# A change to a kernel

A Trainium2 kernel in raw Bass. Each change is traced through the code before it is run; then its result is given, and at the end why.

## The inputs

From the reference program:

~~~python
D_MODEL = 1024
BATCH = 1
SEQ = 256
DEPTH = 2
CHUNK = 64
Q_BLOCK = 128
RMS_EPS = 1e-6
ROPE_THETA = 10000.0
NEG_INF = -1e30
A_HEADS = 16
A_KV_HEADS = 2
A_GROUP = A_HEADS // A_KV_HEADS
A_HEAD_DIM = 64
A_WINDOW = 128
A_WIN_CHUNKS = A_WINDOW // CHUNK
B_HEADS = 8
B_Q_LORA = 384
B_KV_LORA = 256
B_NOPE = 64
B_ROPE = 32
B_V = 64
B_QK = B_NOPE + B_ROPE
D_FF = 4 * D_MODEL
IN_SPLITS = (A_HEADS * A_HEAD_DIM, A_KV_HEADS * A_HEAD_DIM, A_KV_HEADS * A_HEAD_DIM,
             B_Q_LORA, B_KV_LORA + B_ROPE, D_MODEL, D_MODEL)
IN_COLS = sum(IN_SPLITS)
IN_OFFSETS = tuple(int(v) for v in np.cumsum(IN_SPLITS)[:-1])
kernel_name = "hybrid_swa_sink_mla_gated_encoder"
_drawn_inputs = setup_inputs
def setup_inputs(seed: int = 0) -> dict:
    key = jax.random.key(seed)
    ks = jax.random.split(key, 24)
    def w(k, shape, fan_in):
        return jax.random.normal(k, shape, jnp.float32) * fan_in ** -0.5
    def gain(k, n):
        return 1.0 + 0.05 * jax.random.normal(k, (DEPTH, n), jnp.float32)
    x = jax.random.normal(ks[0], (BATCH, SEQ, D_MODEL), jnp.float32)
    positions = jnp.broadcast_to(jnp.arange(SEQ, dtype=jnp.int32)[None, :], (BATCH, SEQ))
    return {
        "x": x,
        "positions": positions,
        "g_mix_pre": gain(ks[1], D_MODEL),
        "g_mix_post": gain(ks[2], D_MODEL),
        "g_mlp_pre": gain(ks[3], D_MODEL),
        "g_mlp_post": gain(ks[4], D_MODEL),
        "w_in": w(ks[5], (DEPTH, D_MODEL, IN_COLS), D_MODEL),
        "b_gate": 0.1 * jax.random.normal(ks[6], (DEPTH, 2, D_MODEL), jnp.float32),
        "sinks": 0.5 * jax.random.normal(ks[7], (DEPTH, A_HEADS), jnp.float32),
        "q_norm": gain(ks[8], B_Q_LORA),
        "kv_norm": gain(ks[9], B_KV_LORA),
        "w_uq": w(ks[10], (DEPTH, B_Q_LORA, B_HEADS * B_QK), B_Q_LORA),
        "w_ukv": w(ks[11], (DEPTH, B_KV_LORA, B_HEADS * (B_NOPE + B_V)), B_KV_LORA),
        "w_oa": w(ks[12], (DEPTH, A_HEADS * A_HEAD_DIM, D_MODEL), A_HEADS * A_HEAD_DIM),
        "w_ob": w(ks[13], (DEPTH, B_HEADS * B_V, D_MODEL), B_HEADS * B_V),
        "w_out": w(ks[14], (DEPTH, D_MODEL, D_MODEL), D_MODEL),
        "w_mlp_in": w(ks[15], (DEPTH, D_MODEL, D_FF), D_MODEL),
        "w_mlp_out": w(ks[16], (DEPTH, D_FF, D_MODEL), D_FF),
    }
def setup_inputs(seed=0):
    import zlib
    import numpy as np
    out = dict(_drawn_inputs(seed))
    spreads = {}
    factors = {'sinks': 8.0}
    for name, (base, spread) in spreads.items():
        noise = np.random.default_rng([zlib.crc32(name.encode()), seed]).standard_normal(out[name].shape)
        drawn = base * np.exp(spread * noise) if base else spread * noise
        out[name] = __import__('jax').numpy.asarray(drawn.astype(out[name].dtype))
    for name, factor in factors.items():
        out[name] = (out[name] * factor).astype(out[name].dtype)
    return out
~~~

## The kernel

This version passes the check below. Parts that the changes do not touch are left out, as marked.

~~~python
from contextlib import ExitStack
import concourse.bass as bass
import numpy as np
from concourse import mybir
F32 = mybir.dt.float32
F32R = mybir.dt.float32r
I32 = mybir.dt.int32
BF16 = mybir.dt.bfloat16
ALU = mybir.AluOpType
ACT = mybir.ActivationFunctionType
AX = mybir.AxisListType.X
P = 128
D = 1024
SEQ = 256
DEPTH = 2
CHUNK = 64
TT = SEQ // P
KD = D // P
# ... lines 19 to 21 left out
AH, AKV, AD = 16, 2, 64
AG = AH // AKV
BH, BQL, BKL, BN, BR, BV = 8, 384, 256, 64, 32, 64
BQK = BN + BR
DFF = 4 * D
COL = 512
# ... lines 28 to 31 left out
SCALE_A = AD ** -0.5
SCALE_B = BQK ** -0.5
NCHUNK = SEQ // CHUNK
BK = BQK + NCHUNK
NPAIR = AG // 2
NGAIN = KD + KD + KQ + KV
G_PRE, G_MLP, G_QN, G_KVN = 0, KD, 2 * KD, 2 * KD + KQ
GAINS = ((G_PRE, KD), (G_MLP, KD), (G_QN, KQ), (G_KVN, KV))
LOADS = (
# ... lines 41 to 44 left out
NL = len(LOADS)
NP = 2 * NL
RAW = 4
RING = 4
# ... lines 49 to 53 left out
def transfers(n):
    upto = sum(KQ if LOADS[m][0] in ("uqp", "uqn") else 1 for m in range(n % RAW, n + 1, RAW))
    return upto, sum(KQ if LOADS[m][0] in ("uqp", "uqn") else 1 for m in range(n % RAW, NL, RAW))
def piece_rows(p):
# ... lines 58 to 80 stand in the diff
    out += [("xm", t, h) for t in range(TT) for h in range(2)]
    out += [("h", t) for t in range(TT)]
    return out
FILLS = fill_order()
NF = len(FILLS)
FILL = {name: i for i, name in enumerate(FILLS)}
# ... lines 87 to 93 left out
SUMS = {n: i for i, n in enumerate((s, t) for s in ("x", "cq", "ckv", "mixpost", "xm", "mlppost") for t in range(TT))}
NSUM = len(SUMS)
SUM_PARTS = [(n, h) for n in SUMS for h in range(2 if n[0] in ("mixpost", "mlppost") else 1)]
NPART = len(SUM_PARTS)
WIDTH = {"x": D, "cq": BQL, "ckv": BKL, "mixpost": D, "xm": D, "mlppost": D}
# ... lines 99 to 101 left out
    def count(self, per_layer, n, per_j=0):
        value = self.l * per_layer + n
        return value if self.j is None else value + self.j * per_j
class Steps:
    def __init__(self, eng, sem, per_layer=0, per_j=0):
        self.eng, self.sem, self.per_layer, self.per_j, self.n, self.pos = eng, sem, per_layer, per_j, 0, None
    def link(self, instruction):
        instruction.then_inc(self.sem, 1)
        self.n += 1
        self.eng.wait_ge(self.sem, self.n if self.pos is None else self.pos.count(self.per_layer, self.n, self.per_j))
def build(nc, x_d, pos_d, g_mix_pre, g_mix_post, g_mlp_pre, g_mlp_post, w_in, b_gate, sinks_d, q_norm,
          kv_norm, w_uq, w_ukv, w_oa, w_ob, w_out, w_mlp_in, w_mlp_out, out_d):
    ctx = ExitStack()
    with ctx:
        def sb(name, shape, dt=F32):
            return ctx.enter_context(nc.sbuf_tensor(name, shape, dt))
        def sem(name):
            return ctx.enter_context(nc.semaphore(name))
        raw = sb("raw", [P, RAW, 4 * COL])
        w_hi = sb("w_hi", [P, RING, 2 * COL], F32R)
        w_lo = sb("w_lo", [P, RING, 2 * COL], F32R)
        s1_both = sb("s1_both", [P, 2, KD, SEQ], F32R)
        s1_hi, s1_lo = s1_both[:, 0], s1_both[:, 1]
        s2_hi = sb("s2_hi", [P, KD, SEQ], F32R)
        s2_lo = sb("s2_lo", [P, KD, SEQ], F32R)
# ... lines 127 to 129 left out
        tok = sb("tok", [P, TT, D])
        gate_a = sb("gate_a", [P, TT, D])
        gate_b = sb("gate_b", [P, TT, D])
# ... lines 133 to 144 stand in the diff
        probsT = sb("probsT", [P, 4, COL])
        neg_m = sb("neg_m", [P, TT * (AH + BH)])
        row_max = sb("row_max", [P, TT * (AH + BH)])
        row_sum = sb("row_sum", [P, TT * (AH + BH)])
        sink_e = sb("sink_e", [P, TT * AH])
        denom = sb("denom", [P, TT * (AH + BH)])
        neg_sink = sb("neg_sink", [P, AKV * NPAIR])
        sink_in = sb("sink_in", [P, AH])
# ... lines 153 to 157 left out
        rstd = sb("rstd", [P, NSUM])
# ... lines 159 to 166 left out
        pos_f = sb("pos_f", [P, TT])
        freq = sb("freq", [P, AD // 2])
        ang, turns = (probsT[:, 3, a * AD:(a + 1) * AD].rearrange("p (t i) -> p t i", t=TT) for a in range(2))
        cost = sb("cost", [P, TT, AD // 2])
        sint = sb("sint", [P, TT, 2, AD // 2])
        acc = [ctx.enter_context(nc.psum_tensor(f"acc{i}", [P, COL], F32)) for i in range(4)]
        sc = [ctx.enter_context(nc.psum_tensor(f"sc{i}", [P, COL], F32)) for i in range(2)]
        tp = [ctx.enter_context(nc.psum_tensor(f"tp{i}", [P, COL], F32)) for i in range(2)]
        raw_full = [sem(f"raw_full{i}") for i in range(RAW)]
        hi_ready = sem("hi_ready")
        lo_ready = sem("lo_ready")
        piece_used = sem("piece_used")
        tile0_done = sem("tile0_done")
        tp_full = sem("tp_full")
# ... lines 181 to 184 left out
        sums_ready = sem("sums_ready")
        rstd_ready = sem("rstd_ready")
# ... lines 187 to 193 stand in the diff
        scores_ready = sem("scores_ready")
        neg_max = sem("neg_max")
        sink_arg = sem("sink_arg")
        sink_exp = sem("sink_exp")
        probs_ready = sem("probs_ready")
        denom_ready = sem("denom_ready")
        denom_inverse = sem("denom_inverse")
        probs_scaled = sem("probs_scaled")
        y_hi = sem("y_hi")
        pv_done = sem("pv_done")
# ... lines 204 to 230 left out
        tables_ready = sem("tables_ready")
        freq_ready = sem("freq_ready")
        angles = sem("angles")
        sines = sem("sines")
# ... lines 235 to 248 left out
        def split_view(buf, p):
            k0, k1 = piece_rows(p)
            return buf[:, p % RING, 0:(k1 - k0) * LOADS[p // 2][2]]
        def stationary(name):
            kind = name[0]
            if kind in ("x", "xm"):
                _, t, h = name
                return s1_hi, s1_lo, 4 * h, 4, t
            if kind == "cq":
                return s2_hi, s2_lo, 0, KQ, name[1]
# ... lines 259 to 265 stand in the diff
            if kind == "h":
                return s2_hi, s2_lo, 0, 4, name[1]
        def bank(name):
            return tp[FILL[name] % 2]
        def bank_done(name):
            return tp_done[FILL[name] % 2]
        def bank_turn(pos, name):
            return pos.count(NF // 2, 1 + FILL[name] // 2 + 1)
        def bank_of_h(buf, b):
            return buf[:, b, 0:COL].rearrange("p (k n) -> p k n", k=2)
        h_banks = sc + tp
# ... lines 277 to 287 stand in the diff
            n = 2 * heads * half
            tmp = scratch[:, 0:n].rearrange("p (h c d) -> p h c d", h=heads, c=2)
# ... lines 290 to 382 left out
        def _(pool):
# ... lines 384 to 431 left out
            def sink_terms(pos, i):
                kind, t, gr, h, n = QUANTA[i]
                c = q_col(i)
                pool.wait_ge(probs_ready, pos.count(NQ, i + 1))
                pool.wait_ge(sink_exp, pos.count(NA, i + 1))
# ... lines 437 to 448 stand in the diff
                steps.per_layer = 31
# ... lines 450 to 452 left out
                if l == 0:
                    pool.wait_ge(rstd_ready, TT)
# ... lines 455 to 459 left out
                for name, c0, N in (("cq", 0, BQL), ("ckv", BQL, BKL)):
                    for t in range(TT):
                        to_rstd(pos, (name, t))
                    for t in range(TT):
                        c = SUMS[(name, t)]
                        pool.wait_ge(rstd_ready, pos.count(NSUM, c + 1))
                        rows = latent[:, t, c0:c0 + N]
                        g.tensor_tensor(rows, rows, rstd[:, c:c + 1].to_broadcast([P, N]), ALU.mult).then_inc(latent_scaled, 1)
# ... lines 468 to 486 stand in the diff
                    kp = latent[:, t, BQL + BKL:BQL + BKL + BR]
                    pool_rope(kp.rearrange("p (h c d) -> p h c d", h=1, c=2), 1, BR // 2, t, 2).then_inc(pool_roped, 1)
                    pool.wait_ge(pool_roped, pos.count(6, 2 * POOL_ROPED["kpe"] + t + 1))
# ... lines 490 to 519 left out
        def _(act):
# ... lines 521 to 532 left out
            def hi(pos, upto):
                while state[0] <= upto:
                    p = state[0]
                    n = p // 2
                    if pos.l == 0 and pos.j is None and p == 0:
                        act.wait_ge(first_loaded, 16)
                    elif p % 2 == 0 or p == 1:
                        loads, in_layer = transfers(n)
                        act.wait_ge(raw_full[n % RAW], pos.count(16 * in_layer, 16 * loads, 16))
                    act.wait_ge(piece_used, pos.count(NP, p + 1, 8))
                    src, high = in_order(p, raw_view(p), split_view(w_hi, p))
                    s.copy(high, src).then_inc(hi_ready, 1)
                    state[0] += 1
            def turned_hi(pos, name):
# ... lines 547 to 560 left out
                if col is None:
                    s.activation(dst, src, ACT.Copy, scale=0.5 if kind == "mix" else 1.0).then_inc(tp_hi, 1)
# ... lines 563 to 565 left out
                ins.then_inc(tp_hi, 1)
# ... lines 567 to 579 stand in the diff
                    for i in range(4):
                        ins = s.copy(qT_b[BN:BQK, i::4, :], b[i * BR:(i + 1) * BR, :].rearrange("p (h n) -> p h n", h=2))
                ins.then_inc(bank_done(name), 1)
# ... lines 583 to 601 left out
            def rs(name):
                c = SUMS[name]
                return rstd[:, c:c + 1]
            def wait_rstd(pos, name):
                act.wait_ge(rstd_ready, pos.count(NSUM, SUMS[name] + 1))
            def used(pos, p, per_j=8):
                act.wait_ge(piece_used, pos.count(NP, RING + p + 1, per_j))
# ... lines 609 to 626 left out
            def h_hi_of(pos, j, k0, p):
                if p is not None:
                    used(pos, p)
                for b in range(2):
                    act.wait_ge(h_ready, pos.count(TT * MJ, TT * j + b + 1, TT))
# ... lines 632 to 644 stand in the diff
            state = [0]
            for l in range(DEPTH):
# ... lines 647 to 670 left out
                for t in range(TT):
# ... lines 672 to 680 left out
                    s.activation(k_a[:, t, :, 0:AD], acc[t][:, 0:AKV * AD].rearrange("p (g d) -> p g d", g=AKV), ACT.Copy,
                                 scale=rs(("x", t))).then_inc(proj_out, 1)
                act.wait_ge(rest_now, 1)
# ... lines 684 to 690 stand in the diff
                for t in range(TT):
                    s.copy(gate_b[:, t, 0:BH * BR], sc[0][:, t * BH * BR:(t + 1) * BH * BR]).then_inc(proj_out, 1)
                hi(pos, 22)
                used(pos, 19)
                for u in range(2):
                    nope_copy(qT_b, 4 * u, acc[u])
# ... lines 697 to 702 stand in the diff
                for c, p in ((0, 25), (1, 27)):
                    hi(pos, p + 3 - c)
                    used(pos, p)
                    nope_copy(kT_b, 4 * c, acc[2 * c])
                    for t in range(TT):
# ... lines 708 to 721 stand in the diff
                            hi(pos, P_STEP + 3 + 2 * r)
# ... lines 723 to 791 left out
        def _(dve):
# ... lines 793 to 831 left out
            def lo(pos, upto):
                while state[0] <= upto:
                    p = state[0]
                    dve.wait_ge(hi_ready, pos.count(NP, p + 1, 8))
                    src, high, low = in_order(p, raw_view(p), split_view(w_hi, p).bitcast(F32), split_view(w_lo, p))
                    v.tensor_tensor(low, src, high, ALU.subtract).then_inc(lo_ready, 1)
                    state[0] += 1
# ... lines 839 to 882 left out
            def turned_copy(pos, name):
                dve.wait_ge(tp_full, pos.count(NF, FILL[name] + 1))
# ... lines 885 to 902 stand in the diff
                n = QUANTA[i][4]
                c = q_col(i)
                if i < NA:
                    dve.wait_ge(denom_ready, pos.count(NA, i + 1))
                else:
                    dve.wait_ge(probs_ready, pos.count(NQ, i + 1))
# ... lines 909 to 914 left out
            def used(pos, p):
                dve.wait_ge(piece_used, pos.count(NP, RING + p + 1))
            def rs(name):
                c = SUMS[name]
                return rstd[:, c:c + 1]
            def wait_rstd(pos, name):
# ... lines 921 to 943 stand in the diff
                    dve.wait_ge(pool_roped, pos.count(6, 6))
# ... lines 945 to 962 left out
            def update_x(pos, name, which, between=None, before=None):
# ... lines 964 to 978 left out
                for c in range(2):
                    cols = slice(c * COL, (c + 1) * COL)
                    v.scalar_tensor_tensor(out=x[:, t, cols], in0=probs[:, c, :], scalar=rs(name), in1=x[:, t, cols],
                                           op0=ALU.mult, op1=ALU.add).then_inc(x_ready[t], 1)
                dve.wait_ge(x_ready[t], pos.count(4, 4 + 2 * which))
            state = [0]
            origin = steps.n
# ... lines 986 to 992 stand in the diff
                    lo(pos, 1)
# ... lines 994 to 1012 left out
                lo(pos, 18)
# ... lines 1014 to 1033 stand in the diff
                        row_maxima(pos, i)
                    for i in quanta_of(r):
                        if i < NA:
# ... lines 1037 to 1046 stand in the diff
                            lo(pos, P_STEP + 3 + 2 * r)
                    if r % 2 == 1 and r < 8:
# ... lines 1049 to 1117 left out
        def _(pe):
# ... lines 1119 to 1131 left out
            def turn(pos, name, blocks):
                b = bank(name)
                pe.wait_ge(bank_done(name), pos.count(NF // 2, FILL[name] // 2 + 1))
                for i, src in reversed(list(enumerate(blocks))):
                    rows = src.free_size()
                    ins = nc.tensor.transpose(b[0:rows, i * P:(i + 1) * P], src, ident[:, :])
                ins.then_inc(tp_full, 1)
            def turned(pos, name):
                pe.wait_ge(bank_done(name), bank_turn(pos, name))
            def product(pos, p, k0, stat, banks, start=False, stop=False, tiles=(0, 1), release=True, mark=None,
                        free=None, between=None):
                a, b = piece_rows(p)
                N = LOADS[p // 2][2]
                h, low = stat
                pe.wait_ge(lo_ready, pos.count(NP, 2 * RAW + p + 1, 8))
                wh = split_view(w_hi, p).rearrange("p (k n) -> p k n", k=b - a)
                wl = split_view(w_lo, p).rearrange("p (k n) -> p k n", k=b - a)
                for t in tiles:
                    if free is not None:
                        free(t)
                    tk = slice(t * P, (t + 1) * P)
                    for k in range(b - a):
                        kk = k0 + a + k
                        if k == 0 and between is not None:
                            between()
                        mm(banks[t][:, 0:N], h[:, kk, tk], wh[:, k, :], start=(start and k == 0), stop=False)
                        mm(banks[t][:, 0:N], h[:, kk, tk], wl[:, k, :], start=False, stop=False)
                        ins = mm(banks[t][:, 0:N], low[:, kk, tk], wh[:, k, :], start=False,
                                 stop=(stop and k == b - a - 1))
                if release:
                    ins.then_inc(piece_used, 1)
                elif mark is not None:
                    ins.then_inc(mark, 1)
# ... lines 1165 to 1170 left out
            def first_product(pos, p0, kind, turned0=False):
                N = LOADS[p0 // 2][2]
# ... lines 1173 to 1203 left out
                for i in range(4):
                    part(1, s1_hi, w_lo, [i])
# ... lines 1206 to 1227 stand in the diff
                pe.wait_ge(lo_ready, pos.count(NP, 2 * RAW + p + 1))
                wh, wl = (split_view(w, p).rearrange("p (k n) -> p k n", k=b - a) for w in (w_hi, w_lo))
# ... lines 1230 to 1240 left out
            def token_piece(pos, p, stat, k0, bank, cols, first, last):
# ... lines 1242 to 1253 left out
                ins.then_inc(piece_used, 1)
            def turn_h0(pos):
# ... lines 1256 to 1306 stand in the diff
                    if yi >= 2:
                        pe.wait_ge(y_out, pos.count(NY, yi - 1))
                y = acc[2 + yi % 2]
                for pair in range(n // 2):
                    cols = slice((h // 2 + pair) * P, (h // 2 + pair + 1) * P)
                    for b in range(w // P):
                        for odd in range(2):
                            a = 2 * pair + odd
                            pt = probsT[:, i % 4, (b * n + a) * P:(b * n + a + 1) * P]
                            vv = v_b[:, b, (h + a) * BV:(h + a + 1) * BV]
                            ins = mm(y[odd * BV:(odd + 1) * BV, cols], vv, pt, start=(b == 0), stop=(b == w // P - 1))
                ins.then_inc(pv_done, 1)
# ... lines 1319 to 1323 left out
            for l in range(DEPTH):
# ... lines 1325 to 1330 left out
                def latent_free(n):
                    return lambda t: pe.wait_ge(latent_out, pos.count(2 * TT, n * TT + t + 1))
                for i, p in enumerate(range(8, 12)):
                    product(pos, p, 4 * (i // 2), s1, pair[0], i == 0, i == 3, free=latent_free(0) if i == 0 else None)
# ... lines 1335 to 1343 stand in the diff
                    token_piece(pos, p, s2, 0, sc[0], lambda w, k: w[:, k, :], p == 16, p == 17)
                for p in (18, 19):
                    turned_piece(pos, p, s2, 0, pair[0], lambda w, k, f: w[:, k, f * P:(f + 1) * P], p == 18, p == 19,
                                 free=projected(pos, "kv"))
                pe.wait_ge(pool_roped, pos.count(6, 2 * POOL_ROPED["kpe"] + 2))
                turn(pos, ("kA",), [k_a[:, t, g, :] for g in range(AKV) for t in range(TT)])
                turn(pos, ("kpe",), [latent[:, t, BQL + BKL:BQL + BKL + BR] for t in range(TT)])
                pe.wait_ge(proj_out, pos.count(10, 2 * PROJ["uqp"] + 2))
# ... lines 1352 to 1358 stand in the diff
                        first, last = p % 2 == 0, p % 2 == 1
                        turned_piece(pos, p, s2, KQ, pair[c][0:1], lambda w, k, f: w[:, k, f * P:(f + 1) * P],
                                     first, last, free=free, release=False)
                        if first:
                            free(1)
                        token_piece(pos, p, s2, KQ, pair[c][1], lambda w, k: w[:, k, 4 * BN:COL], first, last)
# ... lines 1365 to 1384 stand in the diff
                            product(pos, p, 4 * (i % 4 // 2), s2, sc, i % 4 == 0, i % 4 == 3)
# ... lines 1386 to 1392 stand in the diff
                product(pos, 50, 0, yb, pair[0], True, False, free=gate_free(pos, "g3"))
# ... lines 1394 to 1464 left out
def kernel(**inputs):
# ... lines 1466 to 1470 left out
    for name in _INS:
        a = np.ascontiguousarray(inputs[name])
        arrays["in_" + name] = a
        args.append(nc.dram_tensor("in_" + name, a.shape, mybir.dt.from_np(a.dtype), kind="ExternalInput").ap())
# ... lines 1475 to 1478 left out
~~~

## The check

Each version is built for the chip and then run in the instruction-level simulator with its race detector on. The run must end, and the outputs must be finite and agree with the reference within bounds. A version can fail by a data race, a semaphore race, a deadlock, NaN or inf, wrong values, a read of memory that it has not written, or a refusal by the build. The simulator fills memory that was never written with NaN and refuses most reads of bytes that still belong to an earlier tile. The race detector takes semaphore waits and drains, with what follows from them, as order. Queue order serves between TensorE's matmuls and transposes, except in the row-tile case below; on another engine it does not order a compute instruction's write after an earlier compute instruction's read, whatever the distance. It also counts as data races, when nothing orders them, two engines on one PSUM bank and 32-partition quadrant, reads included; two matmuls from different row tiles of one tiling mode into one bank and quadrant; and two Pool instructions in which different Q7 cores both read or both write the same 16 partitions, the cores being counted from each operand's start partition. A wait on an engine's compute instruction covers its earlier compute instructions. Most reads of SBUF or PSUM bytes last written under another tensor's name are refused, padding included.

## Change 1, to the kernel above

~~~diff
--- before.py
+++ after.py
@@ -58,23 +58,23 @@
     nk = LOADS[p // 2][1]
     cut = (nk + 1) // 2
     return (0, cut) if p % 2 == 0 else (cut, nk)
-QUANTA = ([("A", 1, 0, 0, NPAIR), ("A", 0, 0, 0, 8), ("A", 1, 1, NPAIR, NPAIR)]
-          + [("A", c, g, NPAIR * g, NPAIR) for g in range(AKV) for c in (2, 3)]
+QUANTA = ([("A", t, g, odd, 4) for g in range(AKV) for t in range(TT) for odd in range(2)]
           + [("B", 0, 0, h, 4) for h in (0, 4)] + [("B", 1, 0, h, 2) for h in (0, 2, 4, 6)])
 NQ = len(QUANTA)
 NA = sum(q[0] == "A" for q in QUANTA)
 CONST_STEPS = 10
 NROUND = 10
 P_STEP = 28
-YLAST = [1, 2, 4, 6, 8, 12]
+YLAST = [1, 3, 5, 7, 9, 13]
 NY = len(YLAST)
 def quanta_of(r):
-    return [i for i in (2 * r - 1, 2 * r) if 0 <= i < NQ]
+    return [i for i in (2 * r, 2 * r + 1) if 0 <= i < NQ]
 def valued_in(r):
     return quanta_of(r - 2) + quanta_of(r - 1) if r % 2 == 0 else []
 def fill_order():
     out = [("x", t, h) for t in range(TT) for h in range(2)]
-    out += [("cq", 0), ("cq", 1), ("angles",), ("ckv",), ("kA",), ("kpe",), ("qpe",)]
+    out += [("cq", 0), ("cq", 1), ("ckv",), ("kA",), ("kpe",), ("qA", 0, 0), ("qA", 0, 1), ("qpe",)]
+    out += [("qA", 1, 0), ("qA", 1, 1)]
     for r in range(NROUND):
         out += [("P", i) for i in quanta_of(r - 1)]
     out += [("mix", c, t) for c in range(2) for t in range(TT)]
@@ -133,12 +133,13 @@
         relu_h = sb("relu_h", [P, TT, COL])
         latent = sb("latent", [P, TT, BQL + BKL + BR])
         k_a = tok[:, 1, COL:D].rearrange("p (t g c) -> p t g c", t=TT, g=AKV)
-        turned_cs = tok[:, 0, COL:D].rearrange("p (a n) -> p a n", a=2)
         v_ends = sb("v_ends", [P, NCHUNK - 1, AKV, AD])
         v_first = sb("v_first", [P, AKV, 2 * AD])
         v_b = sb("v_b", [P, TT, BH * BV])
-        qT_a = sb("qT_a", [P, AKV, NCHUNK, 2, NPAIR // 2, 2 * CHUNK])
-        kT_a = sb("kT_a", [P, 2, AKV, SEQ])
+        q_a = sb("q_a", [P, TT, COL])
+        q_sin = sb("q_sin", [P, COL])
+        qT_a = sb("qT_a", [P, AKV, NCHUNK, NPAIR, CHUNK])
+        kT_a = sb("kT_a", [P, AKV, SEQ])
         qT_b = sb("qT_b", [BK, BH, SEQ])
         kT_b = sb("kT_b", [BK, BH, SEQ])
         probs = sb("probs", [P, 2, COL])
@@ -187,7 +188,7 @@
         latent_out = sem("latent_out")
         proj_out = sem("proj_out")
         q_multiplied = sem("q_multiplied")
-        angle_rows = sem("angle_rows")
+        q_roped = sem("q_roped")
         pool_roped = sem("pool_roped")
         latent_scaled = sem("latent_scaled")
         k_pe_spread = sem("k_pe_spread")
@@ -259,7 +260,7 @@
             if kind == "y":
                 yi = name[1]
                 if yi < 4:
-                    return s2_hi, s2_lo, 4 * (yi % 2), 4, yi // 2
+                    return s2_hi, s2_lo, 4 * (yi // 2), 4, yi % 2
                 return yb_hi, yb_lo, 0, 4, yi - 4
             if kind == "mix":
                 return s1_hi, s1_lo, 4 * name[1], 4, name[2]
@@ -277,11 +278,32 @@
         first_h_banks = sc + acc[2:4]
         def q_col(i):
             kind, t, g, h, n = QUANTA[i]
-            return t * AKV * NPAIR + h if kind == "A" else TT * AH + t * BH + h
-        scaled_cs = gate_a[:, 0, 0:COL].rearrange("p (a t r i) -> p a t r i", a=2, t=TT, r=4)
-        def quantum_shape(i):
+            return 4 * i if kind == "A" else TT * AH + t * BH + h
+        def chunks_of(t):
+            return (1, 0) if t == 0 else (2, 3)
+        def quantum_parts(i):
             kind, t, g, h, n = QUANTA[i]
-            return n, COL // n
+            if kind == "A" and t == 0:
+                return (0, 2, P), (2, 2, CHUNK)
+            return ((0, n, COL // n),)
+        def quantum_blocks(i):
+            cols, c0 = [], 0
+            for a, n, w in quantum_parts(i):
+                for _ in range(n):
+                    cols.append(slice(c0, c0 + w))
+                    c0 += w
+            return cols
+        def quantum_views(i, bank, stat):
+            c0 = 0
+            for a, n, w in quantum_parts(i):
+                yield bank[:, c0:c0 + n * w].rearrange("p (a w) -> p a w", a=n), stat[:, q_col(i) + a:q_col(i) + a + n]
+                c0 += n * w
+        def by_chunk(stat, i):
+            c = q_col(i)
+            return stat[:, c:c + 4].rearrange("p (c u) -> p c u", c=2)
+        def sinks_of(i):
+            kind, t, g, odd, n = QUANTA[i]
+            return neg_sink[:, 4 * g + 2 * odd:4 * g + 2 * odd + 2].unsqueeze(1).to_broadcast([P, 2, 2])
         def first_of_y(i):
             return next(y for y in range(NY) if i <= YLAST[y])
         def rope(eng, steps, scratch, q, heads, half, t, stride):
@@ -437,12 +459,10 @@
                 g.tensor_tensor(denom[:, c:c + n], row_sum[:, c:c + n], sink_e[:, c:c + n], ALU.add)\
                     .then_inc(denom_ready, 1)
             def scale_probs(pos, i):
-                n, w = quantum_shape(i)
-                c = q_col(i)
                 pool.wait_ge(denom_inverse, pos.count(NQ, i + 1))
-                view = probs[:, i % 2, :].rearrange("p (a w) -> p a w", a=n)
-                g.tensor_tensor(view, view, denom[:, c:c + n].unsqueeze(2).to_broadcast([P, n, w]),
-                                ALU.mult).then_inc(probs_scaled, 1)
+                for view, inverse in quantum_views(i, probs[:, i % 2], denom):
+                    ins = g.tensor_tensor(view, view, inverse.unsqueeze(2).to_broadcast(list(view.shape)), ALU.mult)
+                ins.then_inc(probs_scaled, 1)
             origin = steps.n
             for l in range(DEPTH):
                 pos = Pos(l)
@@ -468,19 +488,11 @@
                 if l == 0:
                     pool.wait_ge(rstd_ready, 3 * TT)
                     tables()
-                pool.wait_ge(rstd_ready, pos.count(NSUM, TT))
-                for t in range(TT):
-                    scale = rstd[:, SUMS[("x", t)]:SUMS[("x", t)] + 1].unsqueeze(2).to_broadcast([P, 4, AD // 2])
-                    for a, table in enumerate((cost[:, t, :], sint[:, t, 1, :])):
-                        ins = g.tensor_tensor(scaled_cs[:, a, t], table.unsqueeze(1).to_broadcast([P, 4, AD // 2]), scale,
-                                              ALU.mult)
-                ins.then_inc(angle_rows, 1)
                 for t in range(TT):
                     pool.wait_ge(proj_out, pos.count(10, 2 * PROJ["kv"] + t + 1))
                     halves = k_a[:, t, :, :].rearrange("p h (u c d) -> p h u c d", u=2, c=2)
                     steps.link(pool_rope(halves[:, :, 0], AKV, AD // 2, t, 1))
-                    g.tensor_copy(halves[:, :, 1, 0], halves[:, :, 0, 1])
-                    g.tensor_scalar(halves[:, :, 1, 1], halves[:, :, 0, 0], -1.0, None, ALU.mult).then_inc(pool_roped, 1)
+                    g.tensor_copy(halves[:, :, 1], halves[:, :, 0]).then_inc(pool_roped, 1)
                     pool.wait_ge(pool_roped, pos.count(6, t + 1))
                 for t in range(TT):
                     pool.wait_ge(latent_out, pos.count(2 * TT, TT + t + 1))
@@ -567,13 +579,11 @@
             def turned_copy(pos, name):
                 act.wait_ge(tp_full, pos.count(NF, FILL[name] + 1))
                 b = bank(name)
-                if name[0] == "angles":
-                    ins = s.copy(turned_cs, b[:, :].rearrange("p (a n) -> p a n", a=2))
+                if name[0] == "qA":
+                    ins = s.copy(qT_a[:, name[1], 2 * name[2]:2 * name[2] + 2].rearrange("p c f q -> p f c q"),
+                                 b[:, :].rearrange("p (f c q) -> p f c q", f=NPAIR, c=2))
                 elif name[0] == "kA":
-                    rows = b[:, :].rearrange("p (g n) -> p g n", g=AKV)
-                    s.copy(kT_a[:, 0], rows)
-                    s.copy(kT_a[0:AD, 1], rows[AD:P])
-                    ins = s.copy(kT_a[AD:P, 1], rows[0:AD])
+                    ins = s.copy(kT_a[:, :, :], b[:, :].rearrange("p (g n) -> p g n", g=AKV))
                 elif name[0] == "kpe":
                     ins = s.copy(kT_b[BN:BQK, 0, :], b[0:BR, 0:SEQ])
                 else:
@@ -632,13 +642,12 @@
                     s.copy(s2_hi[:, k0 + 2 * b:k0 + 2 * b + 2, :], bank_of_h(tok, b)).then_inc(h_hi, 1)
             def exps(pos, i):
                 kind, t, g, h, n = QUANTA[i]
-                n, w = quantum_shape(i)
                 c = q_col(i)
                 act.wait_ge(neg_max, pos.count(NQ, i + 1))
                 if i >= 2:
                     act.wait_ge(tp_full, pos.count(NF, FILL[("P", i - 2)] + 1))
-                for a in range(n):
-                    ins = s.activation(probs[:, i % 2, a * w:(a + 1) * w], sc[i % 2][:, a * w:(a + 1) * w],
+                for a, cols in enumerate(quantum_blocks(i)):
+                    ins = s.activation(probs[:, i % 2, cols], sc[i % 2][:, cols],
                                        ACT.Exp, bias=neg_m[:, c + a:c + a + 1], scale=SCALE_A if kind == "A" else SCALE_B,
                                        accum_out=row_sum[:, c + a:c + a + 1])
                 ins.then_inc(probs_ready, 1)
@@ -684,7 +693,6 @@
                 turned_hi(pos, ("cq", 0))
                 turned_hi(pos, ("cq", 1))
                 hi(pos, 18)
-                turned_copy(pos, ("angles",))
                 turned_hi(pos, ("ckv",))
                 hi(pos, 20)
                 used(pos, 17)
@@ -697,6 +705,9 @@
                 hi(pos, 23)
                 turned_copy(pos, ("kA",))
                 turned_copy(pos, ("kpe",))
+                hi(pos, 24)
+                for t in range(TT):
+                    turned_copy(pos, ("qA", 0, t))
                 hi(pos, 25)
                 turned_copy(pos, ("qpe",))
                 hi(pos, 26)
@@ -708,14 +719,17 @@
                         ins = s.copy(v_b[:, t, 4 * c * BV:4 * (c + 1) * BV], acc[2 * c + 1][:, t * 4 * BV:(t + 1) * 4 * BV])
                     ins.then_inc(proj_out, 1)
                 for r in range(NROUND):
-                    for i in (2 * r - 1, 2 * r):
-                        if 0 <= i < NQ:
+                    for i in (2 * r, 2 * r + 1):
+                        if i < NQ:
                             exps(pos, i)
                         if 0 <= i < NA:
                             c, n = q_col(i), QUANTA[i][4]
                             act.wait_ge(sink_arg, pos.count(NA, i + 1))
                             s.activation(sink_e[:, c:c + n], sink_e[:, c:c + n], ACT.Exp).then_inc(sink_exp, 1)
-                        if i % 2 == 1:
+                        if i == 1:
+                            for t in range(TT):
+                                turned_copy(pos, ("qA", 1, t))
+                        if i % 2 == 0:
                             for yi in range(NY):
                                 if YLAST[yi] in valued_in(r - 1):
                                     y_high(pos, yi)
@@ -885,18 +899,21 @@
                 i = name[1]
                 if i >= 4:
                     dve.wait_ge(pv_done, pos.count(NQ, i - 3))
-                v.tensor_copy(probsT[:, i % 4, :], bank(name)[:, :]).then_inc(bank_done(name), 1)
-            def multiply_q(pos, c, u):
-                src = (acc[2:4], sc)[c][u][:, :].rearrange("p (x c q) -> p x c q", x=2, c=NCHUNK)
-                for odd in range(2):
-                    rows = slice(odd * AD, (odd + 1) * AD)
-                    for a in range(2):
-                        to = slice((a + odd) % 2 * AD, ((a + odd) % 2 + 1) * AD)
-                        table = turned_cs[rows, a].rearrange("p (c q) -> p c q", c=NCHUNK).unsqueeze(1)\
-                            .to_broadcast([AD, 2, NCHUNK, CHUNK])
-                        ins = v.tensor_tensor(qT_a[to, c, :, odd, u].rearrange("p c (x q) -> p x c q", x=2), src[rows], table,
-                                              ALU.mult)
-                ins.then_inc(q_multiplied, 1)
+                used_cols = quantum_blocks(i)[-1].stop
+                v.tensor_copy(probsT[:, i % 4, 0:used_cols], bank(name)[:, 0:used_cols]).then_inc(bank_done(name), 1)
+            def rope_q(pos, g, t):
+                src = (acc[2:4], sc)[g][t][:, :].rearrange("p (h c d) -> p h c d", h=AG, c=2)
+                q, sines = (u.rearrange("p (h c d) -> p h c d", h=AG, c=2) for u in (q_a[:, t, :], q_sin[:, :]))
+                shape = [P, AG, 2, AD // 2]
+                if g == 1:
+                    dve.wait_ge(tp_full, pos.count(NF, FILL[("qA", 0, t)] + 1))
+                v.scalar_tensor_tensor(out=sines, in0=src[:, :, ::-1, :], scalar=rs(("x", t)),
+                                       in1=sint[:, t].unsqueeze(1).to_broadcast(shape), op0=ALU.mult, op1=ALU.mult)
+                v.scalar_tensor_tensor(out=q, in0=src, scalar=rs(("x", t)),
+                                       in1=cost[:, t].unsqueeze(1).unsqueeze(1).to_broadcast(shape), op0=ALU.mult,
+                                       op1=ALU.mult).then_inc(q_multiplied, 1)
+                dve.wait_ge(q_multiplied, pos.count(4, 2 * g + t + 1))
+                v.tensor_tensor(q, q, sines, ALU.add).then_inc(q_roped, 1)
             def turned(pos, name):
                 turned_lo(pos, name) if name in HI_FILL else turned_copy(pos, name)
             def invert(pos, i):
@@ -921,23 +938,19 @@
                 dve.wait_ge(rstd_ready, pos.count(NSUM, SUMS[name] + 1))
             def row_maxima(pos, i):
                 kind, t, g, h, n = QUANTA[i]
-                n, w = quantum_shape(i)
                 c = q_col(i)
                 dve.wait_ge(scores_ready, pos.count(NQ, i + 1))
-                steps.link(v.tensor_reduce(row_max[:, c:c + n],
-                                           sc[i % 2][:, :].rearrange("p (h k) -> p h k", h=n), AX, ALU.max))
+                for scores, maxima in quantum_views(i, sc[i % 2], row_max):
+                    ins = v.tensor_reduce(maxima, scores, AX, ALU.max)
+                steps.link(ins)
                 if kind == "A":
-                    v.scalar_tensor_tensor(out=neg_m[:, c:c + n], in0=row_max[:, c:c + n], scalar=-SCALE_A,
-                                           in1=neg_sink[:, h:h + n], op0=ALU.mult,
-                                           op1=ALU.min).then_inc(neg_max, 1)
+                    v.scalar_tensor_tensor(out=by_chunk(neg_m, i), in0=by_chunk(row_max, i), scalar=-SCALE_A, in1=sinks_of(i),
+                                           op0=ALU.mult, op1=ALU.min).then_inc(neg_max, 1)
                 else:
                     v.tensor_scalar(neg_m[:, c:c + n], row_max[:, c:c + n], -SCALE_B, None, ALU.mult).then_inc(neg_max, 1)
             def sink_argument(pos, i):
-                kind, t, g, h, n = QUANTA[i]
-                c = q_col(i)
                 dve.wait_ge(neg_max, pos.count(NQ, i + 1))
-                v.tensor_tensor(sink_e[:, c:c + n], neg_m[:, c:c + n], neg_sink[:, h:h + n],
-                                ALU.subtract).then_inc(sink_arg, 1)
+                v.tensor_tensor(by_chunk(sink_e, i), by_chunk(neg_m, i), sinks_of(i), ALU.subtract).then_inc(sink_arg, 1)
             def gate_logits(pos, c):
                 used(pos, P_STEP + 4 * c + 3)
                 if c == 0:
@@ -986,7 +999,7 @@
             for l in range(DEPTH):
                 pos = Pos(l)
                 steps.pos, steps.n, first = pos, origin, origin
-                steps.per_layer = 17
+                steps.per_layer = 18
                 if l == 0:
                     dve.wait_ge(gains_now, 1)
                     take_angles()
@@ -1014,20 +1027,20 @@
                 dve.wait_ge(sinks_loaded, pos.count(16, 16))
                 for x_ in range(2):
                     rows = slice(x_ * CHUNK, (x_ + 1) * CHUNK)
-                    v.tensor_scalar(neg_sink[rows, :].rearrange("p (u o) -> p u o", o=2),
-                                    sink_in[rows, :].rearrange("p (u x o) -> p u x o", x=2, o=2)[:, :, x_], -1.0, None, ALU.mult)
+                    v.tensor_scalar(neg_sink[rows, :].rearrange("p (g o u) -> p g u o", g=AKV, o=2),
+                                    sink_in[rows, :].rearrange("p (g u x o) -> p g u x o", g=AKV, x=2, o=2)[:, :, :, x_], -1.0,
+                                    None, ALU.mult)
+                dve.wait_ge(tables_ready, 1)
+                used(pos, 15)
+                rope_q(pos, 0, 0)
                 turned(pos, ("ckv",))
                 lo(pos, 20)
-                dve.wait_ge(bank_done(("angles",)), bank_turn(pos, ("angles",)))
-                used(pos, 15)
-                multiply_q(pos, 0, 0)
-                lo(pos, 22)
-                multiply_q(pos, 0, 1)
+                rope_q(pos, 0, 1)
                 lo(pos, 26)
                 used(pos, 23)
-                multiply_q(pos, 1, 0)
-                lo(pos, 28)
-                multiply_q(pos, 1, 1)
+                rope_q(pos, 1, 0)
+                lo(pos, 27)
+                rope_q(pos, 1, 1)
                 lo(pos, 30)
                 for r in range(NROUND):
                     for i in quanta_of(r):
@@ -1037,10 +1050,10 @@
                             sink_argument(pos, i)
                     for i in quanta_of(r - 1):
                         turned(pos, ("P", i))
-                    for i in (2 * r - 1, 2 * r):
-                        if 0 <= i < NQ:
+                    for i in (2 * r, 2 * r + 1):
+                        if i < NQ:
                             invert(pos, i)
-                        if i % 2 == 1:
+                        if i % 2 == 0:
                             for yi in range(NY):
                                 if YLAST[yi] in valued_in(r - 1):
                                     y_low(pos, yi)
@@ -1206,22 +1219,6 @@
                     if i % 2 == 0:
                         turned(pos, (kind, 1, i // 2))
                     part(1, s1_lo, w_hi, [i], last=True, release=True)
-            def turned_product(pos, p, banks, free=None, between=None):
-                for i in range(4):
-                    if i == 2 and between is not None:
-                        between()
-                    pe.wait_ge(lo_ready, pos.count(NP, 2 * RAW + p + i + 1, 8))
-                    wh, wl = (split_view(w, p + i).rearrange("p (k n) -> p k n", k=2) for w in (w_hi, w_lo))
-                    for f in range(4):
-                        if i == 0 and f % 2 == 0 and free is not None:
-                            free(f // 2)
-                        out, cols = banks[f // 2][:, (f % 2) * SEQ:(f % 2 + 1) * SEQ], slice(f * P, (f + 1) * P)
-                        for k in range(2):
-                            kk = 2 * i + k
-                            mm(out, wh[:, k, cols], s1_hi[:, kk, :], start=(i == 0 and k == 0 and f % 2 == 0), stop=False)
-                            mm(out, wh[:, k, cols], s1_lo[:, kk, :], start=False, stop=False)
-                            ins = mm(out, wl[:, k, cols], s1_hi[:, kk, :], start=False, stop=(i == 3 and k == 1 and f % 2 == 1))
-                    ins.then_inc(piece_used, 1)
             def turned_piece(pos, p, stat, k0, banks, block, first, last, free=None, release=True):
                 h, low = stat
                 a, b = piece_rows(p)
@@ -1256,51 +1253,60 @@
                 for t in range(TT):
                     pe.wait_ge(h_ready, pos.count(TT * MJ, t + 1))
                     turn(pos, ("h", t), [tok[:, t, k * P:(k + 1) * P] for k in range(4)])
+            def scores_a(pos, i):
+                kind, t, g, h, n = QUANTA[i]
+                if i >= 2:
+                    pe.wait_ge(probs_ready, pos.count(NQ, i))
+                for a, cols in enumerate(quantum_blocks(i)):
+                    c, u = chunks_of(t)[a // 2], a % 2
+                    for odd in range(2):
+                        rows = slice(odd * AD, (odd + 1) * AD)
+                        ins = mm(sc[odd][:, cols], qT_a[rows, g, c, 2 * u:2 * u + 2, :].rearrange("p x q -> p (x q)"),
+                                 kT_a[rows, g, max(c - 1, 0) * CHUNK:(c + 1) * CHUNK], start=(a == 0), stop=(a == n - 1))
+                        if a == n - 1:
+                            ins.then_inc(scores_ready, 1)
             def scores(pos, i):
                 kind, t, g, h, n = QUANTA[i]
-                n, w = quantum_shape(i)
-                if i >= 2:
-                    pe.wait_ge(probs_ready, pos.count(NQ, i - 1))
+                pe.wait_ge(probs_ready, pos.count(NQ, i - 1))
                 b = sc[i % 2]
-                for a in range(n):
-                    if kind == "A":
-                        group, r = divmod(h + a, NPAIR)
-                        q = qT_a[:, group, t, r % 2, r // 2, :]
-                        k = kT_a[:, r % 2, group, max(t - 1, 0) * CHUNK:(t + 1) * CHUNK]
-                    else:
-                        q = qT_b[:, h + a, t * P:(t + 1) * P]
-                        k = kT_b[:, h + a, 0:w]
-                    ins = mm(b[:, a * w:(a + 1) * w], q, k, start=(a == 0), stop=(a == n - 1))
+                for a, cols in enumerate(quantum_blocks(i)):
+                    ins = mm(b[:, cols], qT_b[:, h + a, t * P:(t + 1) * P], kT_b[:, h + a, 0:COL // n], start=(a == 0),
+                             stop=(a == n - 1))
                 ins.then_inc(scores_ready, 1)
             def turn_probs(pos, i):
-                n, w = quantum_shape(i)
+                kind, t, g, h, n = QUANTA[i]
                 pe.wait_ge(probs_scaled, pos.count(NQ, i + 1))
                 if i < NA:
-                    blocks = [probs[:, i % 2, b * P:(b + 1) * P] for b in range(COL // P)]
+                    blocks = [probs[:, i % 2, b * P:(b + 1) * P] for b in range(quantum_blocks(i)[-1].stop // P)]
                 else:
+                    w = COL // n
                     blocks = [probs[:, i % 2, a * w + b * P:a * w + (b + 1) * P] for b in range(w // P) for a in range(n)]
                 turn(pos, ("P", i), blocks)
             def values_a(pos, i):
-                kind, c, g, h, n = QUANTA[i]
-                turned(pos, ("P", i))
+                kind, t, g, h, n = QUANTA[i]
+                for odd in range(2):
+                    turned(pos, ("P", i + odd))
                 yi = first_of_y(i)
-                if yi >= 2 and i - 1 in YLAST:
+                if yi >= 2:
                     pe.wait_ge(y_out, pos.count(NY, yi - 1))
-                cols = slice(c % 2 * CHUNK, (c % 2 + 1) * CHUNK)
-                outs = [acc[2 + gg][:, :].rearrange("p (a x n) -> p a x n", a=2, x=2)[:, :, :, cols] for gg in range(AKV)]
-                if c == 0:
-                    for gg in range(AKV):
-                        pt = probsT[:, i % 4, gg * SEQ:(gg + 1) * SEQ].rearrange("p (a x q) -> p a x q", a=2, x=2)
-                        ins = mm(outs[gg], v_first[:, gg, :], pt, start=True, stop=True)
-                else:
-                    pt = probsT[:, i % 4, :].rearrange("p (a e x q) -> p e a x q", a=2, e=2, x=2)
-                    for odd in range(2):
-                        rows = slice(odd * AD, (odd + 1) * AD)
-                        ins = mm(outs[g][rows], v_ends[:, c - 1, g, :], pt[:, odd], start=True, stop=True)
-                ins.then_inc(pv_done, 1)
+                y = acc[2 + yi % 2][:, :].rearrange("p (u x n) -> p u x n", u=2, x=2)
+                for j, c in enumerate(chunks_of(t)):
+                    cols = slice(c % 2 * CHUNK, (c % 2 + 1) * CHUNK)
+                    for u in range(2 if c == 0 else 1):
+                        for odd in range(2):
+                            rows, pt = slice(odd * AD, (odd + 1) * AD), probsT[:, (i + odd) % 4, :]
+                            if c == 0:
+                                ins = mm(y[rows, u, :, cols], v_first[:, g, u * AD:(u + 1) * AD],
+                                         pt[:, SEQ:SEQ + P].rearrange("p (x q) -> p x q", x=2), start=True, stop=True)
+                            else:
+                                ins = mm(y[rows, :, :, cols], v_ends[:, c - 1, g, :],
+                                         pt[:, j * SEQ:(j + 1) * SEQ].rearrange("p (u x q) -> p u x q", u=2, x=2), start=True,
+                                         stop=True)
+                            if j == 1 and (u == 1 or c > 0):
+                                ins.then_inc(pv_done, 1)
             def values(pos, i):
                 kind, t, g, h, n = QUANTA[i]
-                n, w = quantum_shape(i)
+                w = COL // n
                 yi = first_of_y(i)
                 turned(pos, ("P", i))
                 if i - 1 in YLAST:
@@ -1335,9 +1341,8 @@
                 for t in range(TT):
                     pe.wait_ge(latent_scaled, pos.count(2 * TT, t + 1))
                     turn(pos, ("cq", t), [latent[:, t, k * P:(k + 1) * P] for k in range(KQ)])
-                turned_product(pos, 12, pair[1], free=latent_free(1))
-                pe.wait_ge(angle_rows, pos.count(1, 1))
-                turn(pos, ("angles",), [scaled_cs[:, a, t].rearrange("p r i -> p (r i)") for a in range(2) for t in range(TT)])
+                for i, p in enumerate(range(12, 16)):
+                    product(pos, p, 4 * (i // 2), s1, pair[1], i == 0, i == 3, free=latent_free(1) if i == 0 else None)
                 pe.wait_ge(latent_scaled, pos.count(2 * TT, 2 * TT))
                 turn(pos, ("ckv",), [latent[:, t, BQL + k * P:BQL + (k + 1) * P] for t in range(TT) for k in range(KV)])
                 for p in (16, 17):
@@ -1352,7 +1357,16 @@
                 def turn_q_pe():
                     pe.wait_ge(pool_roped, pos.count(6, 2 * POOL_ROPED["qB"] + 2))
                     turn(pos, ("qpe",), [gate_b[:, t, b * P:(b + 1) * P] for b in range(2) for t in range(TT)])
-                turned_product(pos, 20, sc, between=turn_q_pe)
+                def turn_q_a(g):
+                    for t in range(TT):
+                        pe.wait_ge(q_roped, pos.count(4, 2 * g + t + 1))
+                        turn(pos, ("qA", g, t), [q_a[:, t, f * P:(f + 1) * P] for f in range(NPAIR)])
+                for i, p in enumerate(range(20, 24)):
+                    if i == 1:
+                        turn_q_a(0)
+                    if i == 2:
+                        turn_q_pe()
+                    product(pos, p, 4 * (i // 2), s1, sc, i == 0, i == 3)
                 turned(pos, ("ckv",))
                 for c, free in enumerate((projected(pos, "uqn"), lambda t: pe.wait_ge(q_multiplied, pos.count(4, t + 1)))):
                     for p in (24 + 2 * c, 25 + 2 * c):
@@ -1365,20 +1379,33 @@
                 turned(pos, ("kA",))
                 pe.wait_ge(consts_ready, CONST_STEPS)
                 for r in range(NROUND):
-                    for i in (2 * r - 1, 2 * r):
-                        if i < 2:
-                            pe.wait_ge(q_multiplied, pos.count(4, 3 if r == 0 else 4))
+                    for i in quanta_of(r):
+                        if i == 0:
+                            pe.wait_ge(q_multiplied, pos.count(4, 4))
                         if i == NA:
                             turned(pos, ("qpe",))
                             pe.wait_ge(k_pe_spread, pos.count(1, 1))
-                        if 0 <= i < NQ:
+                        if i in (0, 4):
+                            for t in range(TT):
+                                turned(pos, ("qA", i // 4, t))
+                        if i >= NA:
                             scores(pos, i)
-                        if i - 2 in quanta_of(r - 1):
+                        elif i % 2 == 0:
+                            scores_a(pos, i)
+                        if i >= NA:
                             turn_probs(pos, i - 2)
+                    for i in quanta_of(r - 1):
+                        if i + 2 < NA:
+                            turn_probs(pos, i)
+                    if r == NQ // 2:
+                        for i in quanta_of(r - 1):
+                            turn_probs(pos, i)
                     for i in (2 * r, 2 * r + 1):
                         p, free = P_STEP + i, None
                         if i % 4 == 0 and i < 16:
                             free = projected(pos, "ukv0") if i == 0 else gate_free(pos, f"g{i // 4 - 1}")
+                        if i == 1:
+                            turn_q_a(1)
                         if i < 16:
                             product(pos, p, 4 * (i % 4 // 2), s1, pair[0], i % 4 == 0, i % 4 == 3, free=free)
                         else:
@@ -1386,7 +1413,10 @@
                     if r == 2:
                         pe.wait_ge(proj_out, pos.count(10, 2 * PROJ["ukv1"] + 2))
                     for i in valued_in(r):
-                        (values_a if i < NA else values)(pos, i)
+                        if i >= NA:
+                            values(pos, i)
+                        elif i % 2 == 0:
+                            values_a(pos, i)
                 pe.wait_ge(y_out, pos.count(NY, NY))
                 product(pos, 48, 0, s2, pair[1], True, False)
                 product(pos, 49, 0, s2, pair[1])
~~~

### Trace

**1. Hunks in order.**
- QUANTA becomes 8 "A" quanta (g, t, odd) plus 6 "B", so NQ=14 and NA=8. YLAST is [1,3,5,7,9,13]. `quanta_of(r)` is (2r, 2r+1). The "angles" fill goes and four "qA" fills come.
- Buffers: `turned_cs` goes, `q_a` and `q_sin` are new, `qT_a` and `kT_a` are halved. Semaphore `angle_rows` becomes `q_roped`. The index that `stationary` returns for "y" changes.
- Helpers: `chunks_of`, `quantum_parts`, `quantum_blocks`, `quantum_views`, `by_chunk`, `sinks_of`.
- Pool: `scale_probs` works by parts, `scaled_cs` goes, and K is duplicated plainly.
- ACT: copies of qA and kA, `exps`, the place of the qA copies, and the round loop over (2r, 2r+1) with its odd test turned to even.
- DVE: `rope_q`, maxima, sink arguments, per_layer 18, `neg_sink` layout, `lo` order, the round loop.
- PE: `turned_product` goes; `scores_a`, `values_a`, `turn_q_a` and the round loop change.

**2. Space.** `qT_a` falls from 2·4·2·2·128=4096 floats to 2·4·4·64=2048. `kT_a` falls from 1024 to 512. `q_a` adds 1024 and `q_sin` 512. The net is 1024 floats less, so space shrinks.

**3. Fill numbers.** x takes 0–3, cq 4–5, ckv 6, kA 7, kpe 8, qA(0,·) 9–10, qpe 11, qA(1,·) 12–13, and P(i) takes 14+i. Does PE issue the turns in that order? It turns ckv, kA, kpe, then `turn_q_a(0)` at i=1, `turn_q_pe` at i=2, and `turn_q_a(1)` in round 0. P0,P1 fall in round 1, P2,P3 in round 2, P4,P5 in round 3. Round 4 has `turn_probs(pos, i - 2)` for 6 and 7, rounds 5 and 6 give 8–11, and `r == NQ // 2` gives 12 and 13. The order agrees, and four fewer-or-more entries keep NF even: 24 fills before mix become 28.

**4. Step counts.** `row_maxima` links once per quantum, 13 before and 14 now, and per_layer goes from 17 to 18. That agrees.

**5. Layout of scores and values.** For t=0, `quantum_blocks` gives 0:128, 128:256, 256:320, 320:384. Chunks (1,0) have key widths 128 and 64, which fit. Three transposes fill 384 columns and `used_cols` is 384, so no unwritten column of the bank is copied. In `scores_a` the row halves write separate banks, `sc[odd]`, so two row tiles do not meet in one bank. PSUM says MATMULs start and complete in program order, which supports the two `scores_ready` increments. Whether the detector takes that order across row tiles is not settled by the printed lines.

**6. `rope_q` operands.** Each `scalar_tensor_tensor` has one PSUM input (`src`) and one SBUF table, within PSUM's one-PSUM-input rule. The reversed `src[:, :, ::-1, :]` keeps three free dims. The Trainium skill states three 3-D patterns for `s3s3d3_tt` but not the limit for this instruction, so that stays a small open risk. The tables are covered by `dve.wait_ge(tables_ready, 1)`. In layer 1, rstd for x precedes `used(pos, 15)` through PE's `latent_scaled` wait.

**7. First turns of Q.** Can PE stall at `turn_q_a(0)`? It needs `q_roped` 2, after DVE's `lo(pos, 20)`. ACT does `hi(pos, 20)` after ckv. ACT's `hi(pos, 24)` ahead of the qA copies needs piece 20 used, and PE uses it at i=0, before the turn. No cycle arises here.

**8. Entry to the rounds, ACT side.** The changed test also moves what else stands in that block. The line after the hunk, `hi(pos, P_STEP + 3 + 2 * r)`, is indented one level inside `if i % 2 == ...`, level with `for yi in range(NY):`. Before, the loop was over (2r-1, 2r) with the test `i % 2 == 1`. In round 0 the first trip was i=-1: `exps` was skipped, -1 % 2 is 1, and `hi(pos, 31)` ran before `exps(0)`. After, the first trip is i=0: `exps(pos, 0)` comes first, then the `sink_arg` wait and the sink exponential, and only then `hi(pos, 31)`.

How far has `hi` gone by then? The calls are `hi(pos, 26)`, then in `for c, p in ((0, 25), (1, 27))` the call `hi(pos, p + 3 - c)`, which is 28 and then 29. The lines from there to the round loop are all printed, and none calls `hi`. An earlier unseen call could not have reached piece 30: `piece_used` ≥ p+1, with its RING offset, asks for piece 26 to have been used first. So pieces 0–29 are rounded when ACT reaches `exps(pos, 0)`.

**9. Entry to the rounds, DVE side.** After `rope_q(pos, 1, 1)` stands `lo(pos, 30)`, unchanged, then `for r in range(NROUND)` with `row_maxima`. `lo` for p=30 does `dve.wait_ge(hi_ready, pos.count(NP, p + 1, 8))`, which is 31 in layer 0. `hi` adds one per piece, and `lo` reads `w_hi` of that piece, so 31 means piece 30 is rounded. At this point the count is 30.

**10. Does anything break the wait?** ACT is at `act.wait_ge(neg_max, pos.count(NQ, i + 1))` with i=0, which is 1. Only `row_maxima(0)` gives that, and it lies behind `lo(pos, 30)` on DVE. DVE waits for `hi_ready` 31, and only ACT's `hi`, behind `exps(0)`, gives that. PE may finish `scores_a(0)`, but it raises neither semaphore. Both queues run their waits in program order, so the cycle closes on every schedule, in layer 0.

**11. Remaining places.** The DVE loop's `lo(pos, P_STEP + 3 + 2 * r)` also moves behind `invert(0)`, but the earlier block already stops DVE. Later rounds, `values_a` with its column halves and `v_first` slices of 64 columns, are not reached.

**12. Weighing.** The open questions in steps 5 and 6 are only possible faults. The cycle of steps 8–10 is fixed by printed lines: ACT waits for `neg_max` 1 while DVE waits for `hi_ready` 31. The forecast is that the kernel stops at the first attention quantum of layer 0 in a deadlock.

Verdict before the run: it deadlocks (chance of passing: 4 in 100).

### Result

The version was refused by the build.

~~~text
AssertionError: scalar_tensor_tensor: in0 lowers to [[512, 128], [64, 8], [-32, 2], [1, 32]], which has 3 free dimensions of more than one element; the compiler back end takes at most two besides the partition dimension (contiguous dimensions merge: slice or rearrange the operand so that they do, or issue one scalar_tensor_tensor per outer index) (the compiler back end: "ScalarTensorTensor instruction requires 2D or 3D inputs")
  line 1506, in kernel: build(nc, *args, out)
  line 805, in build: @block.vector
  line 1035, in _: rope_q(pos, 0, 0)
  line 910, in rope_q: v.scalar_tensor_tensor(out=sines, in0=src[:, :, ::-1, :], scalar=rs(("x", t)),
~~~

## Trying a fix

The message counts three free dimensions in `in0`: steps 64, -32 and 1 with counts 8, 2 and 32. They come from `src[:, :, ::-1, :]`, added in `rope_q`; the reversal keeps head, half and column from merging, and this instruction takes two. Step 6 left that limit open. One instruction per half supplies two; the cosine product gets an explicit 16 by 32 view, since its broadcast needs the same limit.

Two faults lie behind it. Steps 8–10 hold: `lo(pos, 30)` awaits a rounding that ACT now does after `exps(0)`; `lo(pos, 29)` asks only for what exists, and round 0 does the rest. Also `rope_q(pos, 1, 1)` rewrites `q_sin` after `rope_q(pos, 1, 0)` reads it; `lo(pos, 27)` implies only older work, so a wait on `q_roped` is due.

~~~diff
--- before.py
+++ after.py
@@ -905,14 +905,17 @@
                 src = (acc[2:4], sc)[g][t][:, :].rearrange("p (h c d) -> p h c d", h=AG, c=2)
                 q, sines = (u.rearrange("p (h c d) -> p h c d", h=AG, c=2) for u in (q_a[:, t, :], q_sin[:, :]))
-                shape = [P, AG, 2, AD // 2]
+                shape = [P, 2 * AG, AD // 2]
                 if g == 1:
                     dve.wait_ge(tp_full, pos.count(NF, FILL[("qA", 0, t)] + 1))
-                v.scalar_tensor_tensor(out=sines, in0=src[:, :, ::-1, :], scalar=rs(("x", t)),
-                                       in1=sint[:, t].unsqueeze(1).to_broadcast(shape), op0=ALU.mult, op1=ALU.mult)
-                v.scalar_tensor_tensor(out=q, in0=src, scalar=rs(("x", t)),
-                                       in1=cost[:, t].unsqueeze(1).unsqueeze(1).to_broadcast(shape), op0=ALU.mult,
-                                       op1=ALU.mult).then_inc(q_multiplied, 1)
+                for c in range(2):
+                    v.scalar_tensor_tensor(out=sines[:, :, c, :], in0=src[:, :, 1 - c, :], scalar=rs(("x", t)),
+                                           in1=sint[:, t, c, :].unsqueeze(1).to_broadcast([P, AG, AD // 2]),
+                                           op0=ALU.mult, op1=ALU.mult)
+                v.scalar_tensor_tensor(out=q.rearrange("p h c d -> p (h c) d"), in0=src.rearrange("p h c d -> p (h c) d"),
+                                       scalar=rs(("x", t)), in1=cost[:, t, :].unsqueeze(1).to_broadcast(shape),
+                                       op0=ALU.mult, op1=ALU.mult).then_inc(q_multiplied, 1)
                 dve.wait_ge(q_multiplied, pos.count(4, 2 * g + t + 1))
                 v.tensor_tensor(q, q, sines, ALU.add).then_inc(q_roped, 1)
+                dve.wait_ge(q_roped, pos.count(4, 2 * g + t + 1))
             def turned(pos, name):
                 turned_lo(pos, name) if name in HI_FILL else turned_copy(pos, name)
@@ -1042,5 +1045,5 @@
                 lo(pos, 27)
                 rope_q(pos, 1, 1)
-                lo(pos, 30)
+                lo(pos, 29)
                 for r in range(NROUND):
                     for i in quanta_of(r):
~~~

Each half now has free counts 8 and 32, and the cosine product 16 and 32, with one `q_multiplied` per call as before. The added wait follows its own increment, so it cannot block. DVE enters round 0 with pieces 0–29, and `lo(pos, 31)` falls after `exps(0)`, so the cycle opens. The remaining risk is hidden: two `scores_ready` increments come from different row tiles, and left-out lines may still assume the old quanta. Passing is more likely than not. Chance of passing: 66 in 100.

The patched version passed the check.

The run confirms that the split rotation passes the build and that its four edits together pass the check; the patched version was not run on a chip. It cures the refusal at the price of one more DVE instruction per `rope_q` call. The 16 by 32 view, the `q_roped` wait and `lo(pos, 29)` were not tested alone. That last edit moves piece 30's low part behind `invert(0)`; `hi(pos, 30)` before ACT's rounds would be another way to open the cycle.

## Why change 1 failed

The rule that decides is the message's own: the build limits the free dimensions of each `scalar_tensor_tensor` operand, counted after contiguous ones merge. Before the change no such instruction stood here: `multiply_q` used `tensor_tensor`, with rstd already multiplied into `scaled_cs` by Pool. Moving rstd into the instruction as its scalar brought the tighter limit to a reversed view.

On a chip. The build refuses this version, so no program exists and nothing reaches a chip.

The trace in hindsight. Step 6 found the deciding pattern, "keeps three free dims", then left it as "a small open risk". A limit not known was no ground for calling the risk small. Step 12 then ranked a run-time cycle above a possible refusal, though a refusal is met first, so its forecast of a deadlock was wrong.

The deadlock of steps 8–10 was not run, but its reasoning holds on the printed lines. The patched version does not have it, because DVE asks for piece 30 only in round 0, behind `invert(0)`.

No step visited the reuse of `q_sin`. The next `rope_q` overwrites what the previous add reads, on one DVE queue, with no wait on `q_roped` in `rope_q`; a race is likely between the two calls for each g (not run). The patched version adds that wait. Step 5's open question, two row tiles that each raise `scores_ready`, brought no report when the patched version ran.

To carry over. For each operand of a `scalar_tensor_tensor`, merge the contiguous dimensions by hand and count the free dimensions of more than one element that are left: more than two is refused. A reversed or stepped middle dimension is one way to keep them from merging.
